# A change to a kernel

A Trainium2 kernel in Tile. Each change is traced through the code before it is run; then its result is given, and at the end why.

## The inputs

From the reference program:

~~~python
D_MODEL = 1024
BATCH = 1
SEQ = 512
DEPTH = 1
D_MIX = D_MODEL
DIFF_WIDTH = D_MIX // 2
DIFF_HEADS = 4
DIFF_QK_DIM = 64
DIFF_V_DIM = DIFF_WIDTH // DIFF_HEADS
NSA_WIDTH = D_MIX - DIFF_WIDTH
NSA_HEADS = 8
NSA_HEAD_DIM = NSA_WIDTH // NSA_HEADS
NSA_KV_HEADS = 2
NSA_GROUP = NSA_HEADS // NSA_KV_HEADS
CMP_BLOCK = 32
CMP_STRIDE = 16
CMP_HIDDEN = 256
SEL_BLOCK = 64
SEL_TOPK = 8
N_LOCAL_BLOCKS = 2
FORCE_BONUS = 1000.0
WINDOW = 512
Q_BLOCK = 128
SEL_Q_BLOCK = 32
RMS_EPS = 1e-6
NEG_BIG = -1e30
COL_DIFF_Q = DIFF_HEADS * 2 * DIFF_QK_DIM
COL_DIFF_K = DIFF_HEADS * 2 * DIFF_QK_DIM
COL_DIFF_V = DIFF_WIDTH
COL_DIFF_Z = DIFF_WIDTH
COL_NSA_Q = NSA_WIDTH
COL_NSA_KV = 6 * NSA_KV_HEADS * NSA_HEAD_DIM
COL_NSA_Z = NSA_WIDTH
COL_NSA_GATE = 3 * NSA_HEADS
IN_COLS = COL_DIFF_Q + COL_DIFF_K + COL_DIFF_V + COL_DIFF_Z + COL_NSA_Q + COL_NSA_KV + COL_NSA_Z + COL_NSA_GATE
D_CONV = 512
CONV_K = 3
N_HEADS = 8
HEAD_DIM = 64
D_ATTN = N_HEADS * HEAD_DIM
N_IDX_HEADS = 8
def setup_inputs(seed=0):
    out = dict(first_inputs(seed))
    for name, value in second_inputs(seed + 1).items():
        if name != "x":
            out[name + "_2"] = value
    return out
def setup_inputs(seed=0):
    import zlib
    import numpy as np
    out = dict(_drawn_inputs(seed))
    spreads = {}
    factors = {'norm_g': 2.673,
     'diff_q_norm_g': 4.71,
     'diff_k_norm_g': 5.756,
     'diff_lambda_q1': 34.09,
     'diff_lambda_k2': 3.112,
     'diff_subln_g': 4.824,
     'nsa_q_norm_g': 8.0,
     'nsa_k_norm_g': 8.0,
     'cmp_pos': 3.667,
     'cmp_b1': 8.0,
     'g_mix_2': 2.696,
     'b_gate_2': 8.0,
     'g_ffn_2': 11.792,
     'g_final_2': 7.745,
     'rel_bias_2': 3.434}
    for name, (base, spread) in spreads.items():
        noise = np.random.default_rng([zlib.crc32(name.encode()), seed]).standard_normal(out[name].shape)
        drawn = base * np.exp(spread * noise) if base else spread * noise
        out[name] = __import__('jax').numpy.asarray(drawn.astype(out[name].dtype))
    for name, factor in factors.items():
        out[name] = (out[name] * factor).astype(out[name].dtype)
    return out
~~~

## The kernel

This version passes the check below. Parts that the changes do not touch are left out, as marked.

~~~python
import contextlib
import heapq
import math
import concourse.bass as bass
import concourse.tile as tile
from concourse import mybir
from concourse.masks import make_identity
F32 = mybir.dt.float32
F32R = mybir.dt.float32r
AF = mybir.ActivationFunctionType
OP = mybir.AluOpType
AX = mybir.AxisListType.X
P = 128
T = 512
NT = 4
D = 1024
EPS = 1e-6
NEG = -1e30
TAKEN = -3e38
D_FF = 2816
LAG1, LAG2, DEPTH, AHEAD = 12000, 4000, 8, 2
LAG = {"hid": 6000, "qr": 7500, "kr": 4000, "q": 6000, "k": 11000, "nk": 9500, "i": 6500, "h": 8000, "pc": 7500, "od": 4000, "or": 3000}
FILL = {"b": 900, "c0": 1200, "c1": 2800, "d0": 2000, "d1": 2000, "d2": 500, "d3": 100, "i": 1100, "n0": 1000, "n1": 600, "n2": 1000, "n3": 5100, "t": 1900}
WAHEAD, LOADS, DNS = 3, 6, 4000.0
RAWS = 2
KF = ("11", "21")
SEQ = "d0 d1 n0 n1 n2 d2 d3 n3"
DRAIN = True
CMPAT = 1
ORDER = "dk0 dQ0 kvc dv0 nQ0:01 nkv0:01 dz nkv1 nz nQ1 dQ1 dk1 dv1"
POOL = {"s": 3, "d": 0, "n": 1, "i": 2, "t": 3, "b": 1, "f": 1}
WARM = 24
XP = 2
SPLITS = 3000
BOTH = 0
TAIL = {"d": 1, "n": 0, "b": 2, "c": 0}
BUFS = {"k8": 13, "k4": 13, "kf": 3, "k2": 19, "kh": 4, "sm": 28}
def span(i):
    return (i + 1) * P
class Kernel:
# ... lines 41 to 52 left out
        self.after = None
# ... lines 54 to 64 left out
    def t(self, cls, shape, dt=F32, name="w"):
        return self.pool.tile(shape, dt, name=name, tag=cls, bufs=BUFS[cls])
    def const(self, shape, name, dt=F32):
        return self.pool.tile(shape, dt, name=name, tag="c_" + name, bufs=1)
    def ps(self, shape, dt=F32, name="ps"):
        return self.psum.tile(shape, dt, name=name, tag="ps", bufs=8)
    def spend(self, ns):
        self.clock += ns
        if self.busy:
            return
        self.busy = True
        while self.pending and self.pending[0][0] <= self.clock:
            fn = heapq.heappop(self.pending)[3]
            fn()
        self.busy = False
    def advance(self):
        self.spend(max(0.0, self.pending[0][0] - self.clock))
    def defer(self, ns, fn, tag=None):
        heapq.heappush(self.pending, (self.clock + ns, self.serial, tag, fn))
        self.serial += 1
    def flush(self, tag=None):
        was, self.busy = self.busy, True
        while True:
            due = [e for e in self.pending if tag is None or e[2] == tag]
            if not due:
                break
            e = min(due, key=lambda e: e[:2])
            self.pending.remove(e)
            heapq.heapify(self.pending)
            e[3]()
        self.busy = was
    def drain(self, tag=None):
        while any(tag is None or e[2] == tag for e in self.pending):
            if not self.step():
                self.advance()
    def dense(self, tag, gen):
        self.queue.append((tag, gen, self.after))
    def step(self):
        while self.queue:
            tag, gen, after = self.queue[0]
            if after is not None and after not in self.done:
                return False
            try:
                next(gen)
                return True
            except StopIteration:
                self.queue.pop(0)
                self.done.add(tag)
        return False
    def later(self, fn, keep):
        self.tails.append(fn)
        while len(self.tails) > keep:
            self.tails.pop(0)()
        return fn
    def settle(self, fn=None):
        while self.tails if fn is None else fn in self.tails:
            self.tails.pop(0)()
    def fill(self, ns):
        self.credit = min(self.credit + ns, ns + 1300)
        while self.credit > 0 and self.queue:
            self.filling = True
            went = self.step()
            self.filling = False
            if not went:
                break
    def ensure(self, *tags):
        for tag in tags:
            while tag not in self.done:
                assert self.step() or tag in self.done, tag
            self.drain(tag) if DRAIN else self.flush(tag)
    def mm(self, out, lhsT, rhs, start, stop):
        self.nc.tensor.matmul(out, lhsT, rhs, start=start, stop=stop, skip_group_check=True)
        n = 1
        for s in rhs.shape[1:]:
            n *= s
        four = rhs.dtype == F32
        self.cost = getattr(self, "cost", 0.0) + (max(n * 1.68, 214.0) if four else max(n, 256) * 0.42)
    def mm3(self, out, a, b, start, stop):
        (ah, al), (bh, bl) = a, b
        self.mm(out, ah, bh, start, False)
        self.mm(out, ah, bl, False, False)
        self.mm(out, al, bh, False, stop)
    def tr(self, out, in_, ident):
        self.nc.tensor.transpose(out, in_, ident)
        self.cost = getattr(self, "cost", 0.0) + (56.0 if in_.dtype == F32R else 109.0)
    def tick(self):
        c, self.cost = getattr(self, "cost", 0.0), 0.0
        if self.filling and not self.busy:
            self.credit -= c
        self.spend(c)
    def unit(self, srcs, nk, n, cls="k4", ns=5160.0):
        self.units.append((srcs, nk, n, cls, ns))
    def _load(self):
        srcs, nk, n, cls, _ = self.units[self.loaded]
        raw = self.t(cls, [P, nk, n], F32, "raw")
        for c0, ap in srcs:
            self.nc.sync.dma_start(raw[:, :, c0:c0 + ap.shape[-1]], ap)
        self.raws[self.loaded] = raw
        self.loaded += 1
    def _split(self):
        _, nk, n, cls, _ = self.units[self.split]
        raw = self.raws.pop(self.split)
        hi = self.t(cls, [P, nk, n], F32R, "whi")
        lo = self.t(cls, [P, nk, n], F32R, "wlo")
        self.nc.scalar.copy(hi, raw)
        every = POOL[self.phase]
        (self.nc.gpsimd if every and self.split and self.split % every == 0 else self.nc.vector).tensor_tensor(
            lo, raw, hi.bitcast(F32), op=OP.subtract)
        self.parts[self.split] = (hi, lo)
        self.split += 1
    def prefetch(self, ahead):
        while self.loaded < min(max(self.taken, self.split) + ahead, len(self.units)):
            self._load()
    def take(self):
        j = self.taken
        self.taken += 1
        self.prefetch(RAWS)
        while self.split < len(self.units) and (
                self.split <= j or sum(u[4] for u in self.units[j + 1:self.split]) < SPLITS):
            if self.split >= self.loaded:
# ... lines 185 to 190 left out
def krows(w, k0, nk, c0, n):
    return w[k0 * P:(k0 + nk) * P, c0:c0 + n].rearrange("(k p) n -> p k n", p=P)
def parts_of(total, step):
    out, k = [], 0
    while k < total:
        out.append((k, min(step, total - k)))
        k += step
    return out
def buckets():
    import numpy as np
    n = np.arange(512)
    large = 16 + (np.log(np.maximum(n, 1).astype(np.float32) / np.float32(16))
                  / np.float32(math.log(128 / 16)) * np.float32(16)).astype(np.int32)
    return np.where(n < 16, n, np.minimum(large, 31))
def build(tc, pool, psum, dram, h):
    nc = tc.nc
    K = Kernel(tc, pool, psum, dram, h)
    t, ps, defer, tick = K.t, K.ps, K.defer, K.tick
    V, A, G = nc.vector, nc.scalar, nc.gpsimd
# ... lines 210 to 217 left out
        def __missing__(self, name):
            self[name] = MAKE[name]()
            return self[name]
    S, MAKE = Lazy(), {}
    def copy(eng, o, i):
        if eng is A:
            A.copy(o, i)
        else:
            eng.tensor_copy(o, i)
    def sm(n=8, name="s"):
        return t("sm", [P, n], F32, name)
    def f32(ap):
        return ap.bitcast(F32)
    def bcast(ap, n):
        return bass.AP(tensor=ap.tensor, offset=ap.offset, ap=[[0, P]] + list(ap.ap))
    def gen_ii(tag, lhs, w, cols, n, parts, evac, packed=True, wr=None, beside=(), cls="k4", ns=5160.0):
        for k0, nk in parts:
# ... lines 235 to 239 left out
            for piece in beside:
                piece.load()
        per = 2 if packed else 1
        def gen():
            banks = None
            for pi, (k0, nk) in enumerate(parts):
# ... lines 246 to 249 left out
                for tt in range(NT):
                    a, bank = tt % per, banks[tt // per]
                    for k in range(nk):
                        K.mm3(bank[:, a, :], lhs(k0 + k, tt), (wh[:, k, :], wl[:, k, :]),
                              pi == 0 and k == 0 and a == 0, last and k == nk - 1)
                    if last and a == per - 1:
                        evac(tt - a, per, bank)
                    tick()
# ... lines 258 to 262 left out
    def gen_i(tag, rhs, w, tiles, evac, nk=8, base=0):
# ... lines 264 to 268 left out
        def gen():
            for grp in groups:
                wh, wl = K.take()
                for gi, m in enumerate(grp):
                    o = ps([P, T], name="acc")
                    for k in range(nk):
                        a = (wh[:, k, gi * P:(gi + 1) * P], wl[:, k, gi * P:(gi + 1) * P])
                        K.mm3(o, a, rhs(k), k == 0, k == nk - 1)
                        if k % 2 and k < nk - 1:
                            tick()
                            yield
# ... lines 280 to 303 left out
    def rms_rows(halves, gB, both=False):
        ss, r = sm(2), sm(1)
        xn = [t("k2", [P, T], F32, "xn") for _ in range(2)]
        for c, a in enumerate(halves):
            junk = t("k2", [P, T], F32, "junk")
            A.activation(junk, a, AF.Square, scale=1.0 / 32.0, accum_out=ss[:, c:c + 1])
        if both:
            (G if both == 2 else V).tensor_tensor(xn[1], halves[1], gB[:, T:], op=OP.mult)
        G.tensor_scalar(r, ss[:, 0:1], ss[:, 1:2], EPS, op0=OP.add, op1=OP.add)
        G.tensor_tensor(r, r, mhalf, op=OP.pow)
        V.scalar_tensor_tensor(xn[0], halves[0], r, gB[:, :T], op0=OP.mult, op1=OP.mult)
        if both:
            A.activation(xn[1], xn[1], AF.Copy, scale=r)
        else:
            V.scalar_tensor_tensor(xn[1], halves[1], r, gB[:, T:], op0=OP.mult, op1=OP.mult)
        return xn
    def new_hT():
        return [[t("k8", [P, 4, T], F32R, "hT") for _ in range(2)] for _ in range(2)]
    def put_hT(xn, tt, hT):
        for b in range(2):
            pt = ps([P, 4, P], name="pt")
            for k in range(4):
                K.tr(pt[:, k, :], xn[b][:, k * P:(k + 1) * P], identF)
            s = slice(tt * P, (tt + 1) * P)
            A.copy(hT[0][b][:, :, s], pt)
            V.tensor_sub(hT[1][b][:, :, s], pt, f32(hT[0][b][:, :, s]))
        tick()
    def lhs_of(name):
        def f(k, tt):
            a = S[name]
            if K.pending:
                K.flush((name, tt))
            s = slice(tt * P, (tt + 1) * P)
            return a[0][k // 4][:, k % 4, s], a[1][k // 4][:, k % 4, s]
        return f
    def rhs_of(name):
        def f(k):
            a = S[name]
            for tt in range(NT if K.pending else 0):
                K.flush((name, tt))
            return a[0][k // 4][:, k % 4, :], a[1][k // 4][:, k % 4, :]
        return f
    xin = [t("kf" if tt < 3 else "k4", [P, D], F32, "xt") for tt in range(NT)]
    gB1 = t("k4", [P, D], F32, "gB")
    def x_load(tt):
        for c in range(XP):
            a = slice(c * D // XP, (c + 1) * D // XP)
            (nc.scalar if tt == 1 else nc.sync).dma_start(xin[tt][:, a], x[tt * P:(tt + 1) * P, a])
# ... lines 352 to 366 left out
    NV = 65
    maskc = K.const([P, T], "maskc")
    DM = K.const([P, T], "DM")
# ... lines 370 to 374 left out
    rel_rows = dram.tile([8, 640], F32, name="rel_rows")
    rel_all = dram.tile([8, P, 640], F32, name="rel_all")
    vec = K.const([P, NV], "vec")
    GD = K.const([P, 64], "GD")
    GN = K.const([P, 3, 64], "GN")
# ... lines 380 to 394 left out
        for c, nm in enumerate(("q1", "k1", "q2", "k2")):
# ... lines 396 to 405 left out
        V.tensor_scalar(maskc, dist, 0.0, NEG, op0=OP.is_gt, op1=OP.mult)
# ... lines 407 to 409 left out
        V.tensor_scalar(cmask, cmask, 0.0, NEG, op0=OP.is_gt, op1=OP.mult)
        V.tensor_scalar(rowok, rowok, 31.0, None, op0=OP.is_ge)
# ... lines 412 to 423 left out
    def relative_rows():
# ... lines 425 to 429 left out
        while a < 512:
            b = a
            while b < 512 and bk[b] == bk[a]:
                b += 1
            G.tensor_copy(rel[:, 512 - b:512 - a], rbT[:, int(bk[a]):int(bk[a]) + 1].to_broadcast([8, b - a]))
# ... lines 435 to 438 left out
    def head_rms(view, n):
        sq = t("k2", [P, n, 64], F32, "sq")
        A.activation(sq, view, AF.Square, scale=0.125)
        ss = sm(8)
        V.tensor_reduce(ss[:, :n], sq, axis=AX, op=OP.add)
        V.tensor_scalar(ss[:, :n], ss[:, :n], EPS, None, op0=OP.add)
        r = sm(8)
        G.tensor_tensor(r[:, :n], ss[:, :n], mhalf.to_broadcast([P, n]), op=OP.pow)
        return r
    def cls(n):
        return "k4" if n > 4 else "k2"
    def pair_split(src, n):
        q = t(cls(n), [P, n, 2, 64], F32R, "qs")
        A.copy(q[:, :, 0, :], src)
        V.tensor_sub(q[:, :, 1, :], src, f32(q[:, :, 0, :]))
        return q
    def dup_split(kn, n):
        kh = t(cls(n), [P, n, 2, 64], F32R, "kh")
        kl = t(cls(n), [P, n, 2, 64], F32R, "kl")
        b = kn[:, :, None, :].to_broadcast([P, n, 2, 64])
        A.copy(kh, b)
        V.tensor_sub(kl, b, f32(kh))
        return kh, kl
    def heads_T(src, n, t0, put, wait, tag):
        def go():
            for a in range(n):
                for eng, dst, srcs in put(a):
                    pt = ps([P, len(srcs), P], F32R, name="pt")
                    for c, s in enumerate(srcs):
                        K.tr(pt[:, c, :], s.rearrange("p l d -> p (l d)"), identR)
                    copy(eng, dst[:, :, (t0 + a) * P:(t0 + a + 1) * P], f32(pt))
            tick()
        defer(wait, go, tag)
    def q_evac(dst, qrow, extra=None):
        def evac(t0, n, bank):
            view = bank[:, :, 0:256].rearrange("p a (c d) -> p a c d", d=64)
            view = view[:, 0] if n == 1 else bank.rearrange("p a (c d) -> p (a c) d", d=64)
            m = 4 * n
            if extra is not None:
                extra(t0, bank)
            r = head_rms(view, m)
            def go():
                V.tensor_mul(r[:, :m], r[:, :m], qsc[:, qrow, 0:n].rearrange("p a c -> p (a c)"))
                qn = t("k2", [P, m, 64], F32, "qn")
                V.tensor_tensor(qn, view, r[:, :m, None].to_broadcast([P, m, 64]), op=OP.mult)
                qs = pair_split(qn, m)
                heads_T(qs, n, t0, lambda a: [(A, S[dst], [qs[:, 4 * a + c] for c in range(4)])], LAG["q"], dst)
            defer(LAG["qr"], go, dst)
        return evac
    def dk_evac(u):
        def evac(t0, n, bank):
            view = bank.rearrange("p a (c d) -> p (a c) d", d=64)
            r = head_rms(view, 8)
            R = t("k2", [P, 8, 64], F32, "R")
            G.tensor_tensor(R, GD[:, None, :].to_broadcast([P, 8, 64]), r[:, :, None].to_broadcast([P, 8, 64]),
                            op=OP.mult)
            def go():
                kn = t("k2", [P, 8, 64], F32, "kn")
                V.tensor_tensor(kn, view, R, op=OP.mult)
                kh, kl = dup_split(kn, 8)
                heads_T(None, n, t0, lambda a: [(A, S["dKd%d" % u], [kh[:, 4 * a + c] for c in range(4)]),
                                                (V, S["dKl%d" % u], [kl[:, 4 * a + c] for c in range(4)])],
                        LAG["k"], "dk%d" % u)
            defer(LAG["kr"], go, "dk%d" % u)
        return evac
    def dv_evac(u):
        def evac(t0, n, bank):
            d = S["dV%d" % u]
            A.copy(d[:, 0, t0:t0 + 2, :], bank)
            V.tensor_sub(d[:, 1, t0:t0 + 2, :], bank, f32(d[:, 0, t0:t0 + 2, :]))
        return evac
    def ng_evac(tt, bank):
        ex = sm(24)
        A.activation(ex, bank[:, 0, 256:280], AF.Exp, scale=-1.0)
        V.tensor_scalar(ex, ex, 1.0, None, op0=OP.add)
        V.reciprocal(gates[:, tt, :], ex)
    def softmax_rows(sc, bias, scale, n, z):
        p = t("k2", [P, T], F32, "p")
        nm = sm(1)
        V.tensor_tensor_reduce(out=p[:, :n], in0=sc[:, :n], in1=bias, scale=-scale, scalar=3e38,
                               op0=OP.add, op1=OP.min, accum_out=nm)
        S["exp"] = A.activation(p[:, :n], p[:, :n], AF.Exp, scale=-1.0, bias=nm, accum_out=z).ins
        return p
    def new_PT():
        return ([t("k4", [P, 2, T], F32R, "PTa") for _ in range(2)],
                [t("k2", [P, 2, 256], F32R, "PTb") for _ in range(2)])
    def probs_T(p, i, PT):
        pt = ps([P, i + 1, P], name="pt")
        for kt in range(i + 1):
            K.tr(pt[:, kt, :], p[:, kt * P:(kt + 1) * P], identF)
        m = min(i + 1, 2)
        pieces = [(pt[:, 0:m], [a[:, 0:m, i * P:(i + 1) * P] for a in PT[0]])]
        if i >= 2:
            pieces.append((pt[:, 2:i + 1], [a[:, 0:i - 1, (i - 2) * P:(i - 1) * P] for a in PT[1]]))
        for src, (dh, dl) in pieces:
            A.copy(dh, src)
            V.tensor_sub(dl, src, f32(dh))
        tick()
    def pv(o, PT, vals, first, last):
        for kt in range(NT):
            b = [a[:, kt, kt * P:] for a in PT[0]] if kt < 2 else [a[:, kt - 2, (kt - 2) * P:] for a in PT[1]]
            K.mm3(o[:, kt * P:], vals(kt), b, first and kt == 0, last and kt == NT - 1)
        tick()
    def pv_pair(o, PT, vals, first, last):
        for kt in range(NT):
            v = vals(kt)
            for c in range(2):
                b = PT[0][c][:, kt, kt * P:] if kt < 2 else PT[1][c][:, kt - 2, (kt - 2) * P:]
                K.mm(o[:, kt * P:], v, b, first and kt == 0 and c == 0, last and kt == NT - 1 and c == 1)
        tick()
    def fold(dst, o):
        low = t("k2", [P, T], F32, "low")
        A.copy(low[0:64], o[64:P])
        V.tensor_tensor(dst, o[0:64], low[0:64], op=OP.add)
    def scores(q, kd, kl, n):
        sc = ps([P, n], name="sc")
        K.mm(sc, q, kd[:, :n], True, False)
        K.mm(sc, q, kl[:, :n], False, True)
        return sc
    flight = [0]
    def enter():
        while flight[0] >= DEPTH:
            K.advance()
        flight[0] += 1
    def silu(name):
        if name + "s" not in S:
            z = S[name + "s"] = S[name]
            A.activation(z, z, AF.Silu)
            if name == "dz":
                for hd in range(4):
                    G.tensor_scalar(z[:, hd, :], z[:, hd, :], vec[:, 28:29], 0.8, op0=OP.mult, op1=OP.mult)
        return S[name]
    held, spread_heads = [], [0]
    def diff_head(hd, fill):
# ... lines 573 to 575 left out
        def finish():
            if "dv%d" % u not in K.done:
                return defer(1000, finish, "diff")
            o = ps([P, T], name="o")
# ... lines 580 to 585 left out
            def sums():
# ... lines 587 to 593 left out
                def spread():
                    if "dz" not in K.done:
                        return defer(1000, spread, "diff")
                    rb = ps([P, 4, P], name="pt")
# ... lines 598 to 603 left out
                    spread_heads[0] += 1
                    while held and spread_heads[0] > 2:
                        oTd_split(held.pop())
                    tick()
# ... lines 608 to 619 left out
            def tail(z=z, pp=pp, n=n):
                rz = sm(2)
                V.reciprocal(rz, z)
                V.tensor_mul(rz, rz, c01)
                G.tensor_scalar(pp[1][:, :n], pp[1][:, :n], rz[:, 1:2], 1.0, op0=OP.mult, op1=OP.mult)
                V.scalar_tensor_tensor(pp[0][:, :n], pp[0][:, :n], rz[:, 0:1], pp[1][:, :n], op0=OP.mult, op1=OP.add)
            K.later(tail, TAIL["d"])
            def go(i=i, p=pp[0], tail=tail):
                K.settle(tail)
                flight[0] -= 1
                if i == 0:
                    st["PT"] = new_PT()
                probs_T(p, i, st["PT"])
                if i == NT - 1:
                    defer(LAG2, finish, "diff")
# ... lines 635 to 641 left out
        for nm in ("dQ%d", "dKd%d", "dKl%d", "nQ%d", "nK%d"):
            MAKE[nm % u] = lambda: t("k8", [P, 4, T], F32R, "qk")
        MAKE["dV%d" % u] = lambda: t("k8", [P, 2, 4, 256], F32R, "dV")
    for nm in ("dz", "nz"):
        MAKE[nm] = lambda: t("k8", [P, 4, T], F32, "z")
    def z_evac(name, m0):
        def evac(m, o):
            A.copy(S[name][:, m - m0, :], o)
        return evac
    def nv_make():
        return t("k4", [P, 2, 4, P], F32R, "nV")
    def nkv_evac(g):
        MAKE["nV%d" % g] = nv_make
        def evac(t0, n, bank):
            kv = bank.rearrange("p a (b v d) -> p (a b) v d", v=2, d=64)
            r = head_rms(kv[:, :, 0, :], 4)
            R = t("k2", [P, 2, 2, 64], F32, "R")
# ... lines 659 to 665 left out
            def go():
                kn = t("k2", [P, 4, 64], F32, "kn")
                V.tensor_tensor(kn, kv[:, :, 0, :], R.rearrange("p a b d -> p (a b) d"), op=OP.mult)
                kh, kl = dup_split(kn, 4)
                heads_T(None, n, t0, lambda a: [(A, S["nK%d" % g], [kh[:, 2 * a], kh[:, 2 * a + 1],
                                                                   kl[:, 2 * a], kl[:, 2 * a + 1]])],
                        LAG["nk"], "nkv%d" % g)
            defer(LAG["kr"], go, "nkv%d" % g)
        return evac
    KC = K.const([P, 64], "KC")
# ... lines 676 to 698 left out
    class Compress:
        def __init__(self, v):
            self.v, self.loaded, self.k0 = v, 0, 0
        def load(self):
            if self.loaded < 16:
                K.unit([(0, krows(cw1[self.v], self.loaded, 4, 0, 256))], 4, 256, ns=860.0)
                self.loaded += 4
        def step(self):
# ... lines 707 to 719 left out
            if self.k0 == 16:
                H = t("k2", [P, 256], F32, "H")
# ... lines 722 to 738 left out
    def cmp_finish():
        for v in range(2):
# ... lines 741 to 757 left out
                def go(kd=kd):
                    pk = ps([P, 64], name="pt")
                    K.tr(pk, kd[0:64].rearrange("p a d -> p (a d)"), identF[0:64, 0:64])
                    A.copy(KC, pk)
                    tick()
                defer(2500, go, "kc")
            else:
# ... lines 765 to 771 left out
                def split():
                    VB = t("k4", [P, 8, P], F32R, "VB")
                    A.copy(VB[:, :, 0:64], VBf)
                    V.tensor_sub(VB[:, :, 64:P], VBf, f32(VB[:, :, 0:64]))
                    S["VB"] = VB
                defer(5000, split, "vb")
            tick()
    def cmp_attention(g):
        st = {}
        def rows(tt):
# ... lines 782 to 794 left out
            def tail():
                V.reciprocal(z, z)
                V.tensor_mul(z, z, gates[:, tt, 4 * g:4 * g + 4])
                if tt == 0:
                    V.tensor_scalar(z, z, rowok, None, op0=OP.mult)
                G.tensor_tensor(s, s, z[:, :, None].to_broadcast([P, 4, 32]), op=OP.mult)
            K.later(tail, TAIL["c"])
            def go():
                K.settle(tail)
                if tt == 0:
                    st["pc"] = ps([P, 4, P], name="pt")
                K.tr(st["pc"][:, tt, :], s.rearrange("p a c -> p (a c)"), identF)
                if tt == NT - 1:
                    PC = [t("k2", [P, T], F32R, "PC") for _ in range(2)]
                    pc = st["pc"].rearrange("p a b -> p (a b)")
                    A.copy(PC[0], pc)
                    V.tensor_sub(PC[1], pc, f32(PC[0]))
                    S["PC%d" % g] = PC
                tick()
# ... lines 814 to 816 left out
    def nsa_pair(j, fill, beside=None):
        g = j // 2
        st = {}
        def finish(item):
# ... lines 821 to 826 left out
            def close():
                second = "og" in st
                if "rows%d" % g not in K.done or second and "nz" not in K.done:
                    return defer(1000, close, "nsa")
                K.flush("pc%d" % g)
# ... lines 832 to 834 left out
                tick()
                if not second:
                    st["og"] = t("k2", [P, T], F32, "og")
                og = st["og"]
# ... lines 839 to 845 left out
        for item in range(4):
            if beside is not None and item == CMPAT:
                beside()
            hd, br = 2 * j + item // 2, item % 2
# ... lines 850 to 857 left out
                def tail(z=z, p=p, n=n, i=i, hd=hd, br=br):
                    V.reciprocal(z, z)
                    G.tensor_scalar(p[:, :n], p[:, :n], z, gates[:, i, 8 * (br + 1) + hd:8 * (br + 1) + hd + 1],
                                    op0=OP.mult, op1=OP.mult)
                K.later(tail, TAIL["n"])
                def go(i=i, p=p, item=item, tail=tail):
                    K.settle(tail)
                    flight[0] -= 1
                    if i == 0:
                        st[item] = new_PT()
                    probs_T(p, i, st[item])
                    if i == NT - 1:
                        defer(LAG2, lambda item=item: finish(item), "nsa")
# ... lines 871 to 875 left out
    def oTd_split(hd):
        a = S["oTd"]
        A.copy(a[0][:, hd, :], S["dz"][:, hd, :])
        V.tensor_sub(a[1][:, hd, :], S["dz"][:, hd, :], f32(a[0][:, hd, :]))
    def X_load(src):
        a = [t("k8", [P, NT, T], F32, "X") for _ in range(2)]
        for c in range(2):
            nc.sync.dma_start(a[c], src[:, c * T:(c + 1) * T].rearrange("(a p) n -> p a n", p=P))
        return a
    x1d = dram.tile([T, D], F32, name="x1d")
    MAKE["X"] = lambda: X_load(x)
    def X_store(tt, halves):
        for c in range(2):
            nc.sync.dma_start(x1d[tt * P:(tt + 1) * P, c * T:(c + 1) * T], halves[c])
        if tt == NT - 1:
            S.pop("X")
            MAKE["X"] = lambda: X_load(x1d)
    def pair_lhs(name):
        def f(k, tt):
            s = slice(tt * P, (tt + 1) * P)
            return S[name][0][:, k, s], S[name][1][:, k, s]
        return f
    def add_X(c0):
        def evac(t0, n, bank):
            xs = S["X"][c0 // T][:, t0:t0 + n, c0 % T:c0 % T + 256]
            V.tensor_tensor(xs, bank, xs, op=OP.add)
        return evac
    def add_rows(tt, banks):
        halves = []
        for c in range(2):
            xs = S["X"][c][:, tt, :]
            V.tensor_tensor(xs, banks[c], xs, op=OP.add)
            halves.append(xs)
        return halves
    def gain(name):
        g = t("k4", [P, D], F32, "gB")
        nc.sync.dma_start(g, bcast(h[name][0] if name != "g_final_2" else h[name], D))
        return g
    for nm in ("g_mix_2", "g_ffn_2", "g_final_2"):
        MAKE[nm] = lambda nm=nm: gain(nm)
    def next_norm(gname, tag, store=None):
        def evac(tt, banks):
            halves = add_rows(tt, banks)
            if store is not None:
                store(tt, halves)
            xn = rms_rows(halves, S[gname])
            defer(LAG["h"], lambda: put_hT(xn, tt, S[tag]), (tag, tt))
        return evac
# ... lines 924 to 940 left out
    for nm in ORDER.split():
        nm, _, b = nm.partition(":")
# ... lines 943 to 946 left out
    K.after, nm, k0 = ends[early]
    for c0 in range(0, D, 256):
        gen_ii("%s%d" % (nm, c0), pair_lhs(nm), w_out, [(c0, 256)], 256, [(0, 4)], add_X(c0), wr=k0)
    K.after, nm, k0 = ends[final]
# ... lines 951 to 955 left out
        for nm in ("iQ%d", "bQ%d"):
            MAKE[nm % u] = lambda: t("k8", [P, 4, T], F32R, "qk")
    for nm in ("iK", "bK"):
        MAKE[nm] = lambda: t("k4", [P, 2, T], F32R, "bK")
    def bv_make():
        return t("k2", [P, 4, P], F32R, "bV")
    MAKE["bV"] = bv_make
    def i_evac(u):
        def evac(tt, n, bank):
            qs = pair_split(bank[:, 0, 0:256].rearrange("p (c d) -> p c d", d=64), 4)
            heads_T(None, 1, tt, lambda a: [(A, S["iQ%d" % u], [qs[:, c] for c in range(4)])], LAG["i"], "idx")
            if u == 0:
                kh, kl = dup_split(bank[:, :, 256:320], 1)
                heads_T(None, 1, tt, lambda a: [(V, S["iK"], [kh[:, 0], kl[:, 0]])], LAG["i"], "idx")
            else:
                A.activation(iws[:, tt, :], bank[:, 0, 256:264], AF.Copy, scale=8 ** -0.5 * 64 ** -0.5)
        return evac
    def bq_evac(u):
        def evac(tt, n, bank):
            src = bank[:, 0, 0:256].rearrange("p (c d) -> p c d", d=64)
            qs = t("k2", [P, 4, 2, 64], F32R, "qs")
            A.activation(qs[:, :, 0, :], src, AF.Copy, scale=0.125)
            V.scalar_tensor_tensor(qs[:, :, 1, :], src, 0.125, f32(qs[:, :, 0, :]), op0=OP.mult, op1=OP.subtract)
            heads_T(None, 1, tt, lambda a: [(A, S["bQ%d" % u], [qs[:, c] for c in range(4)])], LAG["i"], "bq")
            if u == 0:
                kh, kl = dup_split(bank[:, :, 256:320], 1)
                heads_T(None, 1, tt, lambda a: [(V, S["bK"], [kh[:, 0], kl[:, 0]])], LAG["i"], "bq")
            else:
                v = S["bV"]
                A.copy(v[:, tt, 0:64], bank[:, 0, 256:320])
                V.tensor_sub(v[:, tt, 64:P], bank[:, 0, 256:320], f32(v[:, tt, 0:64]))
        return evac
    MAKE["yc"] = lambda: [t("k8", [P, 4, T], F32R, "yc") for _ in range(2)]
    for c in range(4):
        MAKE["sg%d" % c] = lambda: t("k8", [P, 4, T], F32, "sg")
    def conv_evac(m, o):
        kind, c = m // 4, m % 4
        if kind == 1:
            S["cc"] = t("k2", [P, T], F32, "cc")
            A.copy(S["cc"], o)
        elif kind == 2:
            u = t("k2", [P, T], F32, "cu")
            V.tensor_tensor(u, o, S["cc"], op=OP.mult)
            y = t("k2", [P, T], F32, "cy")
            w = [vec[:, 16 + 4 * k + c:17 + 4 * k + c] for k in range(3)]
            A.activation(y, u, AF.Copy, scale=w[2])
            V.scalar_tensor_tensor(y[:, 1:], u[:, :T - 1], w[1], y[:, 1:], op0=OP.mult, op1=OP.add)
            V.scalar_tensor_tensor(y[:, 2:], u[:, :T - 2], w[0], y[:, 2:], op0=OP.mult, op1=OP.add)
            S["cy"] = y
        else:
            y = S["cy"]
            V.tensor_tensor(y, o, y, op=OP.mult)
            yh, yl = [a[:, c, :] for a in S["yc"]]
            A.copy(yh, y)
            V.tensor_sub(yl, y, f32(yh))
    def gate_evac(m, o):
        sg = S["sg%d" % (m // 4)][:, m % 4, :]
        if m < 8:
            S["sig"] = A.activation(sg, o, AF.Sigmoid, bias=vec[:, m:m + 1]).ins
        else:
            A.copy(sg, o)
    def ya_evac(m, o):
        sg = S["sg%d" % (m // 4)][:, m % 4, :]
        V.tensor_tensor(sg, o, sg, op=OP.mult)
    MAKE["m"] = lambda: [[t("k8", [P, 4, T], F32R, "mg") for _ in range(2)] for _ in range(2)]
    def yb_evac(m, o):
        mg = t("k2", [P, T], F32, "mg1")
        V.tensor_tensor(mg, o, S["sg%d" % (2 + m // 4)][:, m % 4, :], op=OP.mult)
        G.tensor_tensor(mg, mg, S["sg%d" % (m // 4)][:, m % 4, :], op=OP.add)
        mh, ml = [a[m // 4][:, m % 4, :] for a in S["m"]]
        A.copy(mh, mg)
        V.tensor_sub(ml, mg, f32(mh))
    def rhs4(name):
        def f(k):
            return S[name][0][:, k, :], S[name][1][:, k, :]
        return f
    K.after = None
    gen_ii("idx0", h2l, w_in2, [(2176, 256), (2688, 64)], 320, thirds, i_evac(0), packed=False)
    gen_ii("idx1", h2l, w_in2, [(2432, 256), (2752, 8)], 264, thirds, i_evac(1), packed=False)
    gen_ii("bq0", h2l, w_in2, [(1536, 256), (2048, 64)], 320, thirds, bq_evac(0), packed=False)
    gen_ii("bq1", h2l, w_in2, [(1792, 256), (2112, 64)], 320, thirds, bq_evac(1), packed=False)
    gen_i("conv", h2r, w_in2, [4, 8, 0, 5, 9, 1, 6, 10, 2, 7, 11, 3], conv_evac)
    gen_i("ga", h2r, w_in2, list(range(8)), gate_evac, base=2760)
    gen_i("ya", rhs4("yc"), wa, list(range(8)), ya_evac, nk=4)
    gen_i("gb", h2r, w_in2, list(range(8, 16)), gate_evac, base=2760)
    K.after = "dsa"
    MAKE["at"] = lambda: [t("k8", [P, 4, T], F32R, "at") for _ in range(2)]
    gen_i("yb", rhs4("at"), wb, list(range(8)), yb_evac, nk=4)
    for c0 in range(0, D, 256):
        gen_ii("wo2%d" % c0, lhs_of("m"), w_out2, [(c0, 256)], 256, [(0, 4)], add_X(c0))
    m_lhs = lhs_of("m")
    gen_tt("wo2", lambda k, tt: m_lhs(k + 4, tt), (w_out2, 4), 4, lambda tt, banks: rows_evac(tt, banks))
    K.after = None
    doubles = list(range(11))
    chunks = [(0, 2)] + [(f, 4) for f in range(2, 22, 4)]
    def final_evac(tt, banks):
        halves = add_rows(tt, banks)
        o = rms_rows(halves, S["g_final_2"], True)
        for c in range(2):
            nc.sync.dma_start(out[tt * P:(tt + 1) * P, c * T:(c + 1) * T], o[c])
    def act_make():
        return [t("k8", [P, 4, T], F32R, "act") for _ in range(2)]
    for f0, nf in chunks:
        MAKE["act%d" % f0] = act_make
        lhs = pair_lhs("act%d" % f0)
        K.after = "full%d" % f0
        if f0 + nf < 22:
            for c0 in range(0, D, 256):
                gen_ii("dn%d_%d" % (f0, c0), lhs, wd, [(c0, 256)], 256, parts_of(nf, 2), add_X(c0), wr=f0,
                       cls="k2", ns=DNS)
        else:
            gen_tt("dn", lhs, (wd, f0), nf, final_evac)
    def split_of(src, eng, name, early=False):
        if early:
            both = t("k8", [P, 2, 4, 256], F32R, name + "h")
            hi, lo = both[:, 0], both[:, 1]
        else:
            hi, lo = t("k4", [P, 4, 256], F32R, name + "h"), t("k4", [P, 4, 256], F32R, name + "l")
        A.copy(hi, src)
        eng.tensor_tensor(lo, src, f32(hi), op=OP.subtract)
        return hi, lo
    class Pair:
        def __init__(self, d):
            self.d, self.w, self.b, self.raw = d, {}, {}, None
            self.prepared = 0
        def fetch(self, nm):
            r = t("kf" if nm in KF else "k4", [P, 4, 256], F32, "raw")
            nc.sync.dma_start(r, krows(wg if nm[1] == "1" else wu, 4 * (nm[0] == "2"), 4, self.d * 256, 256))
            return r
        def load(self):
            if self.raw is None:
                self.raw = {nm: self.fetch(nm) for nm in ("11", "21", "12", "22")}
        def begin(self):
            for n, nm in (("1", "11"), ("2", "21")):
                self.w[n] = split_of(self.fetch(nm), V, "w", self.d == 0)
            self.prepared = 2
        def prepare(self, upto):
            steps = ("1", "2", "6", "5", "7", "4", "3")
            self.load()
            R = self.raw
            while self.prepared <= upto and self.prepared < 7:
                n = steps[self.prepared]
                if n == "1":
                    src = R["11"]
                elif n == "2":
                    src = R["21"]
                elif n == "6":
                    self.t1, self.t2 = [t("k4", [P, 4, 256], F32, "sum") for _ in range(2)]
                    V.tensor_tensor(self.t1, R["12"], R["11"], op=OP.subtract)
                    V.tensor_tensor(self.t2, R["22"], self.t1, op=OP.subtract)
                    src = self.t2
                elif n == "5":
                    src = self.t1
                elif n == "7":
                    V.tensor_tensor(R["12"], R["12"], R["22"], op=OP.subtract)
                    src = R["12"]
                elif n == "4":
                    V.tensor_tensor(R["21"], R["21"], self.t2, op=OP.subtract)
                    src = R["21"]
                else:
                    src = R["22"]
                self.w[n] = split_of(src, V, "w")
                self.prepared += 1
        def product(self, n, bank, first):
            wh, wl = self.w.pop(n)
            a = S["hA" + {"1": "11", "2": "12", "3": "S4", "4": "22", "5": "S1", "6": "S2", "7": "S3"}[n]]
            for f in range(2):
                for k in range(4):
                    s = slice(f * P, (f + 1) * P)
                    K.mm3(bank[:, f, :], (wh[:, k, s], wl[:, k, s]), (a[:, 0, k, :], a[:, 1, k, :]),
                          first and f == 0 and k == 0, True)
            tick()
        def keep(self, bank):
            s = t("k2", [P, 2, 256], F32, "part")
            A.copy(s, bank)
            return s
        def add(self, bank, part):
            s = t("k2", [P, 2, 256], F32, "gu")
            V.tensor_tensor(s, bank, part, op=OP.add)
            return s
        def close(self, c, gate, up):
            f0 = next(a for a, n in chunks if a <= 2 * self.d < a + n)
            act, r = S["act%d" % f0], 2 * self.d - f0
            sg = gate if c == 0 else t("k2", [P, 2, 256], F32, "sl")
            A.activation(sg, gate, AF.Silu)
            V.tensor_tensor(sg, up, sg, op=OP.mult)
            hi, lo = [a[:, r:r + 2, c * 256:(c + 1) * 256] for a in act]
            A.copy(hi, sg)
            V.tensor_sub(lo, sg, f32(hi))
        def step(self, n):
            b = self.b
            if n in "125":
                b[n] = ps([P, 2, 256], name="acc")
                self.product(n, b[n], True)
            if n == "1":
                self.p1 = self.keep(b["1"])
            elif n == "2":
                self.gate0 = self.add(b["2"], self.p1)
            elif n == "6":
                self.product(n, b["1"], False)
                self.u2 = self.keep(b["1"])
            elif n == "7":
                self.product(n, b["1"], False)
                u3 = self.keep(b["1"])
                self.up1 = self.add(b["5"], u3)
            elif n == "4":
                self.product(n, b["1"], False)
                self.close(1, b["1"], self.up1)
            elif n == "3":
                self.product(n, b["5"], False)
                self.close(0, self.gate0, self.add(b["5"], self.u2))
    for nm in ("11", "12", "22", "S1", "S2", "S3", "S4"):
        MAKE["hA" + nm] = lambda: t("k8", [P, 2, 4, 256], F32R, "hA")
    rows3, sums3 = {}, {}
    pairs = [Pair(d) for d in doubles]
    def put_hA(tt):
        xn, c = rows3[tt], tt % 2
        if tt < 2:
            blocks = [("11", xn[0]), ("12", xn[1])]
        else:
            s = sums3[tt]
            blocks = [("S2", s[1]), ("S1", s[0]), ("S3", s[2]), ("22", xn[1]), ("S4", s[3])]
        for nm, src in blocks:
            pt = ps([P, 4, P], name="pt")
            for k in range(4):
                K.tr(pt[:, k, :], src[:, k * P:(k + 1) * P], identF)
            hi, lo = [S["hA" + nm][:, a, :, c * P:(c + 1) * P] for a in range(2)]
            A.copy(hi, pt)
            V.tensor_sub(lo, pt, f32(hi))
            tick()
    def rows_evac(tt, banks):
        rows3[tt] = rms_rows(add_rows(tt, banks), S["g_ffn_2"])
        defer(LAG["h"] if tt < 2 else 1e9, lambda: put_hA(tt), ("h3", tt))
        if tt < 2:
            pairs[tt].begin()
        else:
            xn, x0 = rows3[tt], rows3[tt - 2]
            s = sums3[tt] = [t("k2", [P, T], F32, "xs") for _ in range(4)]
            V.tensor_tensor(s[0], xn[0], xn[1], op=OP.add)
            V.tensor_tensor(s[1], s[0], x0[0], op=OP.subtract)
            V.tensor_tensor(s[2], xn[0], x0[0], op=OP.subtract)
            V.tensor_tensor(s[3], x0[1], s[1], op=OP.subtract)
    def feed_forward():
        plan = [(0, "1"), (0, "2"), (1, "1"), (1, "2"), (0, "6"), (0, "5"), (0, "7"), (1, "6"), (0, "4"), (0, "3"),
                (1, "5"), (1, "7"), (2, "1"), (1, "4"), (1, "3")]
        for d in doubles[2:]:
            plan += [(d, n) for n in "2657"] + ([(d + 1, "1")] if d + 1 < 11 else []) + [(d, "4"), (d, "3")]
        need = [(d, "1265743".index(n)) for d, n in plan]
        start, lead = plan.index((0, "3")) + 1, plan.index((2, "3")) + 1
        due = [0.0] * start + [16.0 * (j + 1 - start) / (lead - start) for j in range(start, lead)]
        due += [16.0 + 16.0 * (j + 1 - lead) / 7 for j in range(lead, len(plan))]
        for tt in range(2):
            K.flush(("h3", tt))
        went = 0
        for j, (d, n) in enumerate(plan):
            for tt, at in ((2, 2), (3, 4)):
                if j == at:
                    K.flush(("h3", tt))
            for a in range(j, min(j + WAHEAD, len(plan))):
                pairs[need[a][0]].prepare(need[a][1])
            for a in range(j, min(j + LOADS, len(plan))) if j > 1 else ():
                pairs[plan[a][0]].load()
            if n not in "12":
                for tt in range(2, NT):
                    K.flush(("h3", tt))
            pairs[d].step(n)
            if n == "3":
                K.done.update("full%d" % f0 for f0, nf in chunks if f0 + nf == 2 * d + 2 and d < 10)
            while went < int(due[j] + 1e-6) and K.step():
                went += 1
        K.done.add("full18")
    K.prefetch(1)
    x_load(2)
    K.prefetch(2)
    x_load(3)
    K.prefetch(3)
    for tt in range(NT):
        halves = [xin[tt][:, 0:T], xin[tt][:, T:D]]
        xn = rms_rows(halves, gB1, BOTH)
        if tt == 0:
            K._split()
        put_hT(xn, tt, S["hT"])
        if tt:
            K.step()
    constants()
    K.ensure("dQ0", "dk0")
    def compressed(g):
        if g == 0:
            K.ensure(*[b.split(":")[0] for b in ORDER.split() if ":" in b])
            K.drain("hid")
            K.drain("kc")
        rows = cmp_attention(g)
        for tt in range(NT):
            rows(tt)
            K.fill(FILL["c%d" % g])
        K.done.add("rows%d" % g)
    needs = {"d0": ("dQ0", "dk0"), "d2": ("dQ1", "dk1"), "n0": ("nQ0", "nkv0"), "n2": ("nQ1", "nkv1")}
    jobs = SEQ.split()
    left = [job for job in jobs if job[0] == early]
    for job in jobs:
        kind, c = job[0], int(job[1])
        K.ensure(*needs.get(job, ()))
        K.phase = kind
        if kind == "d":
            diff_head(c, FILL[job])
        else:
            nsa_pair(c, FILL[job], None if c % 2 else lambda: compressed(c // 2))
        if kind == early:
            left.remove(job)
        elif left == []:
            left = None
            K.ensure(early + "z")
            if early == "d":
                K.ensure("dv1")
            K.flush(ends[early][0])
            K.done.add(ends[early][0])
    K.drain()
    K.done.add(ends[final][0])
    K.ensure("wo")
    def index_scores(i, fill):
        n = span(i)
        acc = t("k2", [P, T], F32, "acc")
        for hd in range(8):
            sc = scores(S["iQ%d" % (hd // 4)][:, hd % 4, i * P:(i + 1) * P], S["iK"][:, 0], S["iK"][:, 1], n)
            r = t("k2", [P, T], F32, "r")
            A.activation(r[:, :n], sc, AF.Relu)
            V.scalar_tensor_tensor(acc[:, :n], r[:, :n], iws[:, i, hd:hd + 1],
                                   maskc[:, T - n:] if hd == 0 else acc[:, :n], op0=OP.mult, op1=OP.add)
            tick()
            K.fill(fill)
        return acc
    def top_mask(i, acc, fill):
        n = span(i)
        for _ in range(16):
            m8 = sm(8)
            V.max(m8, acc[:, :n])
            V.match_replace(acc[:, :n], m8, acc[:, :n], TAKEN)
            K.fill(fill)
        V.tensor_scalar(S["M"][:, i - 1, :n], acc[:, :n], TAKEN, NEG, op0=OP.not_equal, op1=OP.mult)
    MAKE["M"] = lambda: t("k8", [P, 3, T], F32, "M")
    dsa_steps = [(hd, i) for hd in range(8) for i in range(NT)]
    bias = {}
    def dsa_bias(k):
        if k >= len(dsa_steps):
            return
        hd, i = dsa_steps[k]
        n = span(i)
        if i == 0:
            S["tb"] = t("k2", [P, T], F32, "tb")
            nc.sync.dma_start(S["tb"], bass.AP(tensor=rel_all.tensor, offset=rel_all.offset + hd * P * 640 + 127,
                                               ap=[[639, P], [1, T]]))
        bias[k] = t("k2", [P, T], F32, "bm")
        G.tensor_tensor(bias[k][:, :n], S["tb"][:, T - n:],
                        maskc[:, T - n:] if i == 0 else S["M"][:, i - 1, :n], op=OP.add)
    def dsa_head(hd, fill):
        st = {}
        def finish():
            e = hd % 2
            o = ps([P, T], name="o")
            pv_pair(o, st["PT"], lambda kt: S["bV"][:, kt, :], True, True)
            if e == 0:
                S["ob"] = t("k2", [P, T], F32, "ob")
            fold(S["ob"][64 * e:64 * e + 64], o)
            if e:
                S["last"] = A.copy(S["at"][0][:, hd // 2, :], S["ob"]).ins
                V.tensor_sub(S["at"][1][:, hd // 2, :], S["ob"], f32(S["at"][0][:, hd // 2, :]))
        for i in range(NT):
            n = span(i)
            enter()
            k = NT * hd + i
            dsa_bias(k + AHEAD)
            z = sm(1)
            sc = scores(S["bQ%d" % (hd // 4)][:, hd % 4, i * P:(i + 1) * P], S["bK"][:, 0], S["bK"][:, 1], n)
            with tc.issue_after(S["sig"]):
                p = softmax_rows(sc, bias.pop(k)[:, :n], 1.0, n, z)
            def tail(z=z, p=p, n=n):
                V.reciprocal(z, z)
                G.tensor_scalar(p[:, :n], p[:, :n], z, 1.0, op0=OP.mult, op1=OP.mult)
            K.later(tail, TAIL["b"])
            def go(i=i, p=p, tail=tail):
                K.settle(tail)
                flight[0] -= 1
                if i == 0:
                    st["PT"] = new_PT()
                probs_T(p, i, st["PT"])
                if i == NT - 1:
                    defer(LAG2, finish)
# ... lines 1343 to 1371 left out
NAMES = [
# ... lines 1373 to 1377 left out
def emit(tc, h, stage="all"):
    with tc.tile_pool(name="sb", bufs=1) as pool, \
            tc.tile_pool(name="ps", bufs=1, space=bass.MemoryType.PSUM) as psum, \
            tc.tile_pool(name="dr", bufs=1, space=bass.MemoryType.DRAM) as dram, \
            contextlib.nullcontext():
        build(tc, pool, psum, dram, h)
def kernel(**inputs):
# ... lines 1385 to 1389 left out
    for name in NAMES:
        a = np.ascontiguousarray(inputs[name])
        arrays["in_" + name] = a
        h[name] = nc.dram_tensor("in_" + name, a.shape, mybir.dt.from_np(a.dtype), kind="ExternalInput").ap()
    h["out"] = nc.dram_tensor("out_0", (1, T, D), F32, kind="ExternalOutput").ap()
# ... lines 1395 to 1399 left out
~~~

## The check

Each version is built for the chip and then run in the instruction-level simulator with its race detector on. The run must end, and the outputs must be finite and agree with the reference within bounds. A version can fail by a data race, a semaphore race, a deadlock, NaN or inf, wrong values, a read of memory that it has not written, or a refusal by the build. The simulator fills memory that was never written with NaN and refuses most reads of bytes that still belong to an earlier tile. Tile gives a tile its slot at its first write; tiles of one tag take their slots in the order in which the code first writes them, while other ready work may be reordered; a deadlock over slots is found when the kernel is built.

## Change 1, to the kernel above

~~~diff
--- before.py
+++ after.py
@@ -1087,10 +1087,12 @@
                 self.raw = {nm: self.fetch(nm) for nm in ("11", "21", "12", "22")}
         def begin(self):
             for n, nm in (("1", "11"), ("2", "21")):
-                self.w[n] = split_of(self.fetch(nm), V, "w", self.d == 0)
+                self.w[n] = split_of(self.fetch(nm), V, "w", self.d != 1)
             self.prepared = 2
         def prepare(self, upto):
             steps = ("1", "2", "6", "5", "7", "4", "3")
+            if self.prepared > upto:
+                return
             self.load()
             R = self.raw
             while self.prepared <= upto and self.prepared < 7:
@@ -1187,7 +1189,8 @@
         rows3[tt] = rms_rows(add_rows(tt, banks), S["g_ffn_2"])
         defer(LAG["h"] if tt < 2 else 1e9, lambda: put_hA(tt), ("h3", tt))
         if tt < 2:
-            pairs[tt].begin()
+            for p in ((0, 2), (1,))[tt]:
+                pairs[p].begin()
         else:
             xn, x0 = rows3[tt], rows3[tt - 2]
             s = sums3[tt] = [t("k2", [P, T], F32, "xs") for _ in range(4)]
@@ -1196,10 +1199,10 @@
             V.tensor_tensor(s[2], xn[0], x0[0], op=OP.subtract)
             V.tensor_tensor(s[3], x0[1], s[1], op=OP.subtract)
     def feed_forward():
-        plan = [(0, "1"), (0, "2"), (1, "1"), (1, "2"), (0, "6"), (0, "5"), (0, "7"), (1, "6"), (0, "4"), (0, "3"),
-                (1, "5"), (1, "7"), (2, "1"), (1, "4"), (1, "3")]
+        plan = [(0, "1"), (0, "2"), (2, "1"), (2, "2"), (1, "1"), (1, "2"), (0, "6"), (0, "5"), (0, "7"), (1, "6"),
+                (0, "4"), (0, "3"), (1, "5"), (1, "7"), (1, "4"), (1, "3")]
         for d in doubles[2:]:
-            plan += [(d, n) for n in "2657"] + ([(d + 1, "1")] if d + 1 < 11 else []) + [(d, "4"), (d, "3")]
+            plan += [(d, n) for n in "2657"[d == 2:]] + ([(d + 1, "1")] if d + 1 < 11 else []) + [(d, "4"), (d, "3")]
         need = [(d, "1265743".index(n)) for d, n in plan]
         start, lead = plan.index((0, "3")) + 1, plan.index((2, "3")) + 1
         due = [0.0] * start + [16.0 * (j + 1 - start) / (lead - start) for j in range(start, lead)]
@@ -1208,7 +1211,7 @@
             K.flush(("h3", tt))
         went = 0
         for j, (d, n) in enumerate(plan):
-            for tt, at in ((2, 2), (3, 4)):
+            for tt, at in ((2, 4), (3, 6)):
                 if j == at:
                     K.flush(("h3", tt))
             for a in range(j, min(j + WAHEAD, len(plan))):
~~~

### Trace

1. The hunks, in order.
- `begin`: `self.d != 1` replaces `self.d == 0`, so pairs 0 and 2 split into "k8" tiles [P,2,4,256], while pair 1 uses four "k4" tiles.
- `prepare`: returns before `self.load()` when `self.prepared > upto`. This moves the first writes of the raw tiles (tags "kf" and "k4").
- `rows_evac`: tt=0 begins pairs 0 and 2, tt=1 begins pair 1. This uses two more "kf" raws and two more "k8" tiles.
- `plan`: (2,"1") and (2,"2") come after (0,"2"); pair 2's later list is "657". PSUM "acc" banks are taken in a new order.
- The flush points of ("h3",2) and ("h3",3) move to j=4 and j=6.

2. "k8" slots (13, each 8 KiB per partition). Around the last wo2 rows the printed tiles are X 2, m 4 and the begun weights 4, which makes 10; hA11 and hA12 make 12. The five other hA tiles are first written from the flush at j=4, after the products of j=0 to 3 have been emitted. Those products read the four begun weights and pop them, and m has been consumed by "wo2". Later, X 2, hA 7 and act 4 make 13. So "k8" fits. sg0 to sg3 have their last printed readers in `yb_evac`.

3. Which pieces does product "2" read? `product` uses hA11 for "1" and hA12 for "2". Both are written by `put_hA(0)` and `put_hA(1)`, flushed before the loop. (2,"1") and (2,"2") therefore have their data at j=2 and 3, and `self.w` holds "1" and "2" for pair 2 from `begin`. This closes on `for tt in range(2): K.flush(("h3", tt))`.

4. PSUM: b["1"] of pairs 0, 2 and 1 stay open, while each b["2"] ends with `add`. With b["5"] of pair 0 that is 4 held, then 2.b1, 1.b1 and 1.b5 plus the dn banks. Each is its own tile in its own bank, and `first and f == 0 and k == 0` starts each once. As the Trainium skill's PSUM page puts it, `first_mm` clears only the bank it writes, so the new interleaving does not spoil open sums. Eight slots suffice by the printed takes.

5. Due counts: (0,"3") is at index 11, so start = 12. The opening list has 16 entries, and pair 2 then adds 6,5,7,(3,"1"),4,3 at indices 16 to 21, so lead = 22. The 16 steps are spread over 10 trips and are complete at j=21. Pair 1 "3" at j=15 precedes pair 2 "3" at j=21, so act2 is full when "full2" is set. Nothing breaks there. The body of `gen_ii` is partly left out, and nothing rests on it.

6. The order of the raw loads, by hand. The early return raises a question: who now loads pair 0 first?
- j=0: prepare for a=0,1,2: (0,"1"), (0,"2"), (2,"1"), with upto 0, 1, 0. Each pair has prepared = 2, so all return with no load. The `load` loop is empty, since it runs only `if j > 1`.
- j=1: a=1,2,3: (0,"2"), (2,"1"), (2,"2"). All return.
- j=2: a=2,3,4: (2,"1"), (2,"2"), (1,"1"). All return. The load loop then takes a=2..7, which is (2,"1"), (2,"2"), (1,"1"), (1,"2"), (0,"6"), (0,"5"). So `pairs[2].load()` comes first, then pair 1, then pair 0.

Before the change, `prepare` called `self.load()` unconditionally, so at j=0 pair 0 and then pair 1 were loaded. The order is now reversed, with pair 2 in front.

7. The "kf" slots: `BUFS["kf"]` is 3, and `fetch` uses "kf" for "11" and "21". The begin raws (six of them) are read only by `split_of`, so those slots come back. The first writes then run 2.11, 2.21, 1.11, 1.21, 0.11, 0.21. The first three fill the tag, and 1.21 must wait until one of 2.11, 2.21 or 1.11 is released.

8. Who reads those three last?
- 1.11: `V.tensor_tensor(self.t1, R["12"], R["11"], op=OP.subtract)` in step "6" of pair 1; steps "1" and "2" are skipped because prepared is 2.
- 2.11: the same line for pair 2.
- 2.21: `V.tensor_tensor(R["21"], R["21"], self.t2, ...)` and the split of "4" of pair 2, which need pair 2's t2.

9. Can pair 1's t1 run ahead of pair 0's? The calls run as follows. At j=4, a=4,5,6 reaches (0,"6") with upto 2, so pair 0's "6" is emitted. At j=5 comes (0,"5"), at j=6 (0,"7"), and at j=7 a=9 is (1,"6"). Pair 2's "6" comes at j=14 (a=16). All the `t1` tiles are `t("k4", ..., "sum")`. Tiles of one tag are first written in code order, so pair 0's t1 is written before pair 1's t1 and pair 2's t1. Reordering of ready work does not lift that.

10. The cycle.
- Pair 0's t1 reads 0.11.
- 0.11 is first written after 1.21 in tag "kf".
- 1.21 needs the release of 1.11, 2.11 or 2.21.
- Each of those releases needs pair 1's t1, pair 2's t1 or pair 2's t2, all of tag "k4" and all first written after pair 0's t1.

No other reader frees a "kf" slot, since the three holders have none besides those of step 8. Whether "k4" has 13 slots or more makes no difference, because the order alone binds. The cycle is closed on every schedule.

11. Did the old order escape it? There the "kf" writes ran 0.11, 0.21, 1.11, 1.21. Pair 0's t1 needs only 0.11, the first of them, and its run frees the slot for 1.21. The chain moved forward, so the model agrees with the passing version.

12. Remaining places. The flush indices 4 and 6 precede (0,"6") at j=6, which reads hAS2, and the `n not in "12"` guard flushes both anyway. `sums3` is written in `rows_evac` before feed_forward. No operand changes engine, dtype or memory, and the "kf" and "k8" pools do not grow in bytes.

13. Weighing: values, PSUM and "k8" hold. The one fault is the load order 2, 1, 0 against the use order 0, 1, 2 with three "kf" slots. It binds while slots are assigned, before any simulation. The forecast is a deadlock over slots, found at the build.

Verdict before the run: it deadlocks (chance of passing: 4 in 100).

### Result

The version deadlocked.

~~~text
DeadlockException: Deadlock detected!
Tile raw_8657 (needed by I-8658, InstDMACopy from kernel.py::1083) is waiting for a slot of tag 'kf' of pool 'sb' (bufs=3); all of that tag's slots are held by raw_8647, raw_8649, raw_8655.
If the tiles on a line above must be live at the same time, raise bufs= for their tag or give some of them another tag.
  line 1398, in kernel: with tile.TileContext(nc, schedule_with_timeline_sim=True) as tc:
~~~

## Trying a fix

Step 10 found it, on step 6's load order: raw_8657 is pair 1's "21", and raw_8647, raw_8649 and raw_8655 are 2.11, 2.21 and 1.11, filling the three "kf" slots. Loading the raws in the order of use avoids this: the `load` loop can skip begun products.

~~~diff
--- before.py
+++ after.py
@@ -1218,5 +1218,6 @@
                 pairs[need[a][0]].prepare(need[a][1])
             for a in range(j, min(j + LOADS, len(plan))) if j > 1 else ():
-                pairs[plan[a][0]].load()
+                if need[a][1] >= pairs[need[a][0]].prepared:
+                    pairs[need[a][0]].load()
             if n not in "12":
                 for tt in range(2, NT):
~~~

Pair 0 now loads at j=2, pair 1 at j=4 after pair 0's t1, pair 2 at j=11 and pair 3 at j=14. In code order "kf" peaks at 3 of 3 and, inside `feed_forward`, "k4" at 12 of 13. The longer-lived `gate0` of pair 2 brings "k2" to about 17 of 19 by a count that partly rests on left-out lines. "k8" reaches 13 of 13 without a spare. A hidden slot fault there is the remaining risk; a pass is likely. Chance of passing: 86 in 100.

The patched version passed the check.

The run confirms that loading in order of use removes the deadlock; the patched version was not run on a chip. The patch cures the fault and keeps the new plan, the `begin` calls and the flush points. It gives up early raw loads: pair 1's move from j=2 to j=4, and pair 2's from j=2 to j=11. The "k2" count remains an estimate resting partly on left-out lines, and no run tested a hunk alone. The printed lines show no other place to mend.

## Why change 1 failed

The rule that decides the case comes from the check's text: tiles of one tag are first written in code order, so a tile that waits for a slot holds back each later tile of its tag. Before the change, `prepare` called `self.load()` unconditionally. Pair 0 was therefore loaded first, and the first reader to free a "kf" slot depended on no tile queued behind the waiting one.

On a chip. The build stops while the instructions are being ordered, so no program exists and nothing reaches a chip.

The trace in hindsight. Steps 6 to 10 decided it, and they hold. Recounted: start = 12, lead = 22, (1,"6") prepared at j=7, pair 2's "6" at j=14. The patched version keeps the new plan, the `begin` calls and the flush points, so in its run the doubts of steps 2 to 5 about "k8", data, PSUM and due counts stayed harmless. `gen_ii`, partly left out, and `gen_tt`, whose body is not printed, carried none of the finding.

To carry over. When an early return or a reordered plan changes which tile of a tag is written first, list that tag's first writes in code order, then check, for each tile that must wait for a slot, that at least one tile holding a slot can be released without needing the waiting tile or a later one in the list, directly or through the write order of another tag.
